# A change to a kernel

A Trainium2 kernel in Tile. Each change is traced through the code before it is run; then its result is given, and at the end why.

## The inputs

From the reference program:

~~~python
D_MODEL = 1024
BATCH = 1
SEQ = 512
DEPTH = 1
D_MIX = D_MODEL
D_CONV = 512
N_CONV_GROUPS = 8
CONV_WIDTH = 3
N_HEADS = 8
HEAD_DIM = 64
D_ATTN = N_HEADS * HEAD_DIM
D_IN = 3 * D_CONV + 3 * D_ATTN
MOBA_BLOCK = 256
MOBA_TOPK = 3
Q_CHUNK = 64
N_GROUPS = 4
EXPERTS_PER_GROUP = 8
N_EXPERTS = N_GROUPS * EXPERTS_PER_GROUP
TOP_K_INNER = 2
D_EXPERT = 512
DISPATCH_BLOCK = 256
PLE_DIM = 256
LN_EPS = 1e-5
DEEPNORM_ALPHA = (2 * DEPTH) ** 0.25
DEEPNORM_BETA = (8 * DEPTH) ** -0.25
kernel_name = "hymba_conv_moba_hmoe_deepnorm"
_drawn_inputs = setup_inputs
def setup_inputs(seed: int = 0) -> dict:
    key = jax.random.key(seed)
    ks = jax.random.split(key, 20)
    f32 = jnp.float32
    nrm = lambda k, shape, sc: jax.random.normal(k, shape, f32) * sc
    L = DEPTH
    return {
        "x": nrm(ks[0], (BATCH, SEQ, D_MODEL), 1.0),
        "p": nrm(ks[1], (DEPTH, BATCH, SEQ, PLE_DIM), 1.0),
        "w_in": nrm(ks[2], (L, D_MODEL, D_IN), D_MODEL ** -0.5),
        "w_conv": nrm(ks[3], (L, CONV_WIDTH, D_CONV), CONV_WIDTH ** -0.5),
        "w_out": nrm(ks[4], (L, D_MIX, D_MODEL), D_MIX ** -0.5 * DEEPNORM_BETA),
        "ln1_g": 1.0 + nrm(ks[5], (L, D_MODEL), 0.02),
        "ln1_b": nrm(ks[6], (L, D_MODEL), 0.02),
        "w_router_g": nrm(ks[7], (L, D_MODEL, N_GROUPS), D_MODEL ** -0.5),
        "b_router_g": nrm(ks[8], (L, N_GROUPS), 0.01),
        "w_router_e": nrm(ks[9], (L, D_MODEL, N_EXPERTS), D_MODEL ** -0.5),
        "b_router_e": nrm(ks[10], (L, N_EXPERTS), 0.01),
        "w_gate": nrm(ks[11], (L, N_EXPERTS, D_MODEL, D_EXPERT), D_MODEL ** -0.5),
        "w_up": nrm(ks[12], (L, N_EXPERTS, D_MODEL, D_EXPERT), D_MODEL ** -0.5),
        "w_down": nrm(ks[13], (L, N_EXPERTS, D_EXPERT, D_MODEL), D_EXPERT ** -0.5 * DEEPNORM_BETA),
        "w_ple_gate": nrm(ks[14], (L, D_MODEL, D_MODEL), D_MODEL ** -0.5),
        "w_ple_proj": nrm(ks[15], (L, PLE_DIM, D_MODEL), PLE_DIM ** -0.5 * DEEPNORM_BETA),
        "ln2_g": 1.0 + nrm(ks[16], (L, D_MODEL), 0.02),
        "ln2_b": nrm(ks[17], (L, D_MODEL), 0.02),
    }
def setup_inputs(seed=0):
    import zlib
    import numpy as np
    out = dict(_drawn_inputs(seed))
    spreads = {}
    factors = {'b_router_g': 21.743, 'b_router_e': 8.0, 'ln2_g': 8.181, 'ln2_b': 8.22}
    for name, (base, spread) in spreads.items():
        noise = np.random.default_rng([zlib.crc32(name.encode()), seed]).standard_normal(out[name].shape)
        drawn = base * np.exp(spread * noise) if base else spread * noise
        out[name] = __import__('jax').numpy.asarray(drawn.astype(out[name].dtype))
    for name, factor in factors.items():
        out[name] = (out[name] * factor).astype(out[name].dtype)
    return out
~~~

## The kernel

This version passes the check below. Parts that the changes do not touch are left out, as marked.

~~~python
from collections import deque
from contextlib import ExitStack
from functools import partial
import concourse.bass as bass
import concourse.tile as tile
from concourse import mybir
from concourse._compat import with_exitstack
F32 = mybir.dt.float32
F32R = mybir.dt.float32r
BF16 = mybir.dt.bfloat16
I32 = mybir.dt.int32
U32 = mybir.dt.uint32
AF = mybir.ActivationFunctionType
ALU = mybir.AluOpType
AX = mybir.AxisListType
P = 128
T = 512
NT = T // P
D = 1024
KD = D // P
NH = 8
HD = 64
NE = 32
EPG = 8
FE = 512
CAP = 64
NBLK = T // CAP
GE = 4
NG = NE // GE
NP = NE // 2
NR = 8 + NE
ALPHA = 2.0 ** 0.25
EPS = 1e-5
NEG = -1.0e30
SEL = 1024.0
N_SLOTS = 23
WARM = 9
AHEAD, AHEAD_R = {}, 1
PLE_EARLY, PLE = 1, {6: 3, 8: 3, 10: 3, 12: 3, 13: 1, 14: 2}
WEIGHTS = [1.5, 0, 1.5, 0] + [3, 1.5] + [0, 1.5, 0]
C_ID = 0
C_TRI = C_ID + P
C_MASK = C_TRI + P
C_IOTA = C_MASK + P
C_EIOTA = C_IOTA + CAP
C_GIOTA = C_EIOTA + NE
C_SMOD = C_GIOTA + NE
C_KEY = C_SMOD + 1
C_KE = C_KEY + (NBLK - 1) * NE
C_KO = C_KE + (NBLK - 1) * NE
C_END = C_KO + (NBLK - 1) * NE
class Big:
    def __init__(self, s, t):
        self.s, self.t = s, t
def quarter(t, i):
    return t[:, i * 512:(i + 1) * 512]
class Slots:
    def __init__(self, pool, n):
        self.pool, self.q, self.n = pool, deque(range(n)), 0
    def take(self, shape, dtype=F32):
        s = self.q.popleft()
        self.n += 1
        return Big(s, self.pool.tile(list(shape), dtype, tag=f"u{s}", name=f"big{self.n}"))
    def give(self, *bigs):
        for b in bigs:
            self.q.append(b.s)
    def left(self):
        return len(self.q)
@with_exitstack
def hybrid_moe_layer_kernel(ctx: ExitStack, tc: tile.TileContext, xT, xtok, pT, w_in, w_conv, w_out, ln1, w_r,
# ... lines 71 to 73 left out
    cpool = ctx.enter_context(tc.tile_pool(name="cpool", bufs=1))
    upool = ctx.enter_context(tc.tile_pool(name="upool", bufs=1))
    spool = ctx.enter_context(tc.tile_pool(name="spool", bufs=2))
    psum = ctx.enter_context(tc.tile_pool(name="psum", bufs=1, space=bass.MemoryType.PSUM))
    slots = Slots(upool, N_SLOTS)
    banks = {"mm": 2, "s": 3, "y": 2, "z": 1}
    def ps(tag):
        return psum.tile([P, 512], F32, tag=tag, name=f"ps_{tag}", bufs=banks[tag])
    def sm(name, shape, dtype=F32, bufs=2):
        return spool.tile(list(shape), dtype, tag=name, name=name, bufs=bufs)
    def split(hi, lo, raw):
        nc.scalar.copy(hi, raw)
        nc.vector.tensor_sub(lo, raw, hi.bitcast(F32))
    def split_parts(hi, lo, raw, n):
        a = hi.t.shape[1] // n
        for i in range(n):
            c = slice(i * a, (i + 1) * a)
            split(hi.t[:, c], lo.t[:, c], raw.t[:, c])
            if i == n - 1:
                slots.give(raw)
            yield
    def mm3(o, ah, al, bh, bl, first, last):
        nc.tensor.matmul(o, ah, bh, start=first, stop=False)
        nc.tensor.matmul(o, ah, bl, start=False, stop=False)
        nc.tensor.matmul(o, al, bh, start=False, stop=last)
# ... lines 99 to 101 left out
    def pump(reserve, ahead=99):
        while queue and slots.left() > reserve and len(loaded) < ahead and queue[0][0] not in closed:
            key, src, shape = queue.popleft()
            b = slots.take(shape)
            if callable(src):
                src(b.t)
            else:
                nc.sync.dma_start(b.t, src)
            loaded[key] = b
    wants, got = deque(), {}
    def claim(key, shape, dtype=F32, urgent=False):
        (wants.appendleft if urgent else wants.append)((key, shape, dtype))
    def serve(all_=True):
        while wants and slots.left():
            key, shape, dtype = wants.popleft()
            got[key] = slots.take(shape, dtype)
        if all_ and not wants:
            pump(0)
    def grab(key):
        if key not in got:
            serve(False)
        return got.pop(key)
    def need(key):
        while key not in loaded:
            pump(slots.left() - 1)
        return loaded.pop(key)
    cs = cpool.tile([P, C_END], F32, name="cs")
    wconv = cpool.tile([P, 4, 3], F32, name="wconv")
    wr = cpool.tile([P, KD, NR], F32, name="wr")
    br = cpool.tile([1, NR], F32, name="br")
    one1 = cpool.tile([1, P], F32, name="one1")
    ident = cs[:, C_ID:C_ID + P]
    iota = cs[:, C_IOTA:C_IOTA + CAP]
    eiota = cs[:, C_EIOTA:C_EIOTA + NE]
    giota = cs[:, C_GIOTA:C_GIOTA + NE]
    smod = cs[:, C_SMOD:C_SMOD + 1]
    identb = cpool.tile([P, P], BF16, name="identb")
    trib = cpool.tile([P, P], BF16, name="trib")
    maskb = cpool.tile([P, P], BF16, name="maskb")
    onesb = cpool.tile([P, P], BF16, name="onesb")
    lnc = cpool.tile([P, 4], F32, name="lnc")
    zerob = cpool.tile([P, P], BF16, name="zerob")
    nc.gpsimd.memset(onesb, 1.0)
    nc.gpsimd.memset(zerob, 0.0)
    nc.gpsimd.memset(one1, 1.0)
    nc.gpsimd.memset(lnc[:, 0:1], EPS)
    nc.gpsimd.memset(lnc[:, 3:4], EPS * D)
    nc.gpsimd.memset(lnc[:, 1:2], -0.5)
    nc.gpsimd.memset(lnc[:, 2:3], -1.0)
    warm = ps("z")
    for _ in range(WARM):
        nc.tensor.matmul(warm, zerob, onesb[:, 0:1].to_broadcast([P, 512]), start=True, stop=True)
# ... lines 154 to 157 left out
    for k, e in first:
        nc.sync.dma_start(xr[k // 4].t[:, k % 4:k % 4 + e - k], xT[:, k:e])
        nc.sync.dma_start(w0.t[:, k:e], w_in[order[0]][:, k:e])
    for c in order[1:]:
        queue.append((("w", c), w_in[c], [P, KD, 256]))
    pump(0, 2)
    nc.sync.dma_start(cs, cst)
    nc.sync.dma_start(wconv, w_conv)
    nc.sync.dma_start(wr, w_r)
    nc.sync.dma_start(br, b_r)
    for j in (2, 3):
        queue.append((("wo", j), w_out[j], [P, 2, D]))
    for j in range(2):
        queue.append((("x", j), xtok[j], [P, 2, D]))
    for j in (0, 1):
        queue.append((("wo", j), w_out[j], [P, 2, D]))
    queue.append((("ln1",), ln1.broadcast_to([P, 2 * D]), [P, 2 * D]))
    def load_half(n, h, q, t):
        for i in range(2):
            nc.sync.dma_start(t[:, i].rearrange("p (a n) -> p a n", a=2),
                              w_e[n, 8 + 2 * q + i][:, :, h * 512:(h + 1) * 512])
    def proj_part(t, c):
        return t[:, 1024 + (c % 2) * 512:1536 + (c % 2) * 512].rearrange("p (k n) -> p k n", k=2)
    def load_proj(t, c):
        nc.sync.dma_start(proj_part(t, c), w_pp[:, :, c * 256:(c + 1) * 256])
    def load_pq(t):
        nc.sync.dma_start(t[:, 0:2 * T].rearrange("p (k n) -> p k n", k=2), pT)
        load_proj(t, 0)
        load_proj(t, 1)
    tasks = {}
    for n in sorted(PLE):
        t = PLE_EARLY + sum(len(v) for v in tasks.values())
        tasks[n] = list(range(t, t + PLE[n]))
# ... lines 191 to 207 left out
    for k, e in first:
        a, b = k // 4, slice(k % 4, k % 4 + e - k)
        split(xh[a].t[:, b], xl[a].t[:, b], xr[a].t[:, b])
        split(wh.t[:, k:e], wl.t[:, k:e], w0.t[:, k:e])
    slots.give(*xr, w0)
    nc.gpsimd.tensor_copy(identb, ident)
    nc.gpsimd.tensor_copy(trib, cs[:, C_TRI:C_TRI + P])
    nc.gpsimd.tensor_copy(maskb, cs[:, C_MASK:C_MASK + P])
    heads = {}
    vt = slots.take([P, NT, FE])
    yah = slots.take([P, 4, T], F32R)
    yal = slots.take([P, 4, T], F32R)
    att = {}
    ybank = {}
    def head_tiles(half):
        u = [slots.take([P, 4 * T], F32R) for _ in range(3)]
        for h in range(4):
            heads[4 * half + h] = [quarter(u[i].t, h) for i in range(3)]
        heads[("u", half)] = u
    def put_q(hp, o):
        for h in range(2):
            r, z = slice(64 * h, 64 * h + 64), slice(64 - 64 * h, 128 - 64 * h)
            q = heads[2 * hp + h][0]
            nc.scalar.activation(q[r], o[r], AF.Copy, scale=HD ** -0.5)
            nc.vector.scalar_tensor_tensor(q[z], o[r], HD ** -0.5, q[r].bitcast(F32), op0=ALU.mult, op1=ALU.subtract)
    def put_k(hp, o):
        for h in range(2):
            r, z = slice(64 * h, 64 * h + 64), slice(64 - 64 * h, 128 - 64 * h)
            _, kh, kl = heads[2 * hp + h]
            nc.scalar.copy(kh[r], o[r])
            nc.scalar.copy(kh[z], o[r])
            nc.vector.tensor_sub(kl[r], o[r], kh[r].bitcast(F32))
            nc.vector.tensor_sub(kl[z], o[r], kh[r].bitcast(F32))
    def att_bufs(n):
        return [quarter(att[n].t, 2 * (n % 2) + h) for h in range(2)]
# ... lines 243 to 262 left out
    def att_turn(n):
        i = n % 4
        for h, p in enumerate(att_bufs(n)):
            t = ps("y")
            for j in range(i + 1):
                nc.tensor.transpose(t[:, j * P:(j + 1) * P], p[:, j * P:(j + 1) * P], ident)
            (nc.scalar.copy if h else nc.vector.tensor_copy)(p[:, 0:(i + 1) * P], t[:, 0:(i + 1) * P])
    def att_values(n):
        hp, i = divmod(n, 4)
        pts = att_bufs(n)
# ... lines 273 to 288 left out
    def att_step(limit):
        a, b, c = pos
        if a < limit:
            att_scores(a)
            pos[0] += 1
        if b < a - 1 or a == limit and b < a:
            att_turn(b)
            pos[1] += 1
        if c < b:
            att_values(c)
            pos[2] += 1
# ... lines 300 to 318 left out
    def load_wo(j):
        raw = need(("wo", j))
        woh[j], wol[j] = slots.take([P, 2, D], F32R), slots.take([P, 2, D], F32R)
        return split_parts(woh[j], wol[j], raw, 2)
    parts = deque()
    def step_pieces(i):
        for _ in range((2, 1, 1, 2)[i]):
            piece()
    def ready_chunk(ci):
        raw = need(("w", order[ci]))
        h, l = slots.take([P, KD, 256], F32R), slots.take([P, KD, 256], F32R)
        ready[ci] = (h, l)
        return split_parts(h, l, raw, 4)
    def piece():
        while parts:
            try:
                return next(parts[0])
            except StopIteration:
                parts.popleft()
# ... lines 338 to 402 left out
    def project(tt, half, yh, yl, js):
        o = ps("mm")
        ts, cs_ = slice(tt * P, (tt + 1) * P), slice(half * 512, (half + 1) * 512)
        for k in range(4):
            j, r = js[k // 2], k % 2
            mm3(o, yh.t[:, k, ts], yl.t[:, k, ts], woh[j].t[:, r, cs_], wol[j].t[:, r, cs_], k == 0, k == 3)
        return o
    xres = [need(("x", j)) for j in range(2)]
    def row(tt, half=None):
        t = xres[tt // 2].t[:, tt % 2]
        return t if half is None else t[:, half * 512:(half + 1) * 512]
    for tt in range(NT):
# ... lines 415 to 422 left out
    def norm(t, st, g, b):
        mv, rs = sm("mv", [P, 2]), sm("rs", [P, 1])
        nc.vector.bn_aggr(mv, st)
        nc.gpsimd.tensor_tensor(rs, mv[:, 1:2], lnc[:, 0:1], op=ALU.add)
        nc.gpsimd.tensor_tensor(rs, rs, lnc[:, 1:2], op=ALU.pow)
        nc.vector.scalar_tensor_tensor(t, t, mv[:, 0:1], g, op0=ALU.subtract, op1=ALU.mult)
        nc.vector.scalar_tensor_tensor(t, t, rs, b, op0=ALU.mult, op1=ALU.add)
# ... lines 430 to 433 left out
    rm = cpool.tile([P, NT, NE], F32, name="rm")
    rmb = cpool.tile([P, NT, NE], BF16, name="rmb")
    mb = cpool.tile([P, NT, NE], BF16, name="mb")
    wtok = cpool.tile([P, NT, NE], F32, name="wtok")
    def mix_row(tt):
        st = sm("st", [P, 2, 6])
        for half in range(2):
            o = project(tt, half, ych, ycl, (0, 1))
            r = row(tt, half)
            nc.vector.tensor_add(r, r, o)
            nc.vector.bn_stats(st[:, half], r)
        norm(row(tt), st, ln1t.t[:, 0:D], ln1t.t[:, D:2 * D])
    def turn_row(tt):
        t = row(tt)
        for q in range(2):
            o = ps("y")
            for k in range(4):
                c = 4 * q + k
                nc.tensor.transpose(o[:, k * P:(k + 1) * P], t[:, c * P:(c + 1) * P], ident)
            (nc.vector.tensor_copy if tt == NT - 1 and q else nc.scalar.copy)(
                x1T[tt // 2].t[:, 4 * q:4 * q + 4, (tt % 2) * P:(tt % 2 + 1) * P], o.rearrange("p (k n) -> p k n", k=4))
        h, l = x1h[tt // 2].t[:, tt % 2], x1l[tt // 2].t[:, tt % 2]
        nc.scalar.copy(h, t)
        nc.gpsimd.tensor_sub(l, t, h.bitcast(F32))
        if tt % 2:
            slots.give(xres[tt // 2])
    def logits(tt):
        o = ps("s")
        hs = [slice(i * CAP, (i + 1) * CAP) for i in range(2)]
        for h in hs:
            nc.tensor.matmul(o[h, 0:NR], one1[:, h], br, start=True, stop=False)
        for k in range(KD):
            for i, h in enumerate(hs):
                c = (tt % 2) * P + i * CAP
                nc.tensor.matmul(o[h, 0:NR], x1T[tt // 2].t[:, k, c:c + CAP], wr[:, k], start=False, stop=(k == KD - 1))
        return o
    wsp = cpool.tile([P, NT, NE, 2], F32R, name="wsp")
    lgs = cpool.tile([P, NT, 4], F32, name="lgs")
    gtop = cpool.tile([P, NT, 8], F32, name="gtop")
    etop = cpool.tile([P, NT, 8], F32, name="etop")
    jf = cpool.tile([P, NT, 2], F32, name="jf")
    m1 = cpool.tile([P, NT, NE], F32, name="m1")
    def route(tt, o):
        i8, gf, le, j8 = sm("i8", [P, 8], U32), sm("gf", [P, 1]), sm("le", [P, NE]), sm("j8", [P, 8], U32)
        nc.vector.max(gtop[:, tt], o[:, 0:8])
        nc.vector.max_index(i8, gtop[:, tt], o[:, 0:8])
        nc.vector.tensor_copy(gf, i8[:, 0:1])
        nc.vector.tensor_scalar(le, giota, gf, NEG, op0=ALU.not_equal, op1=ALU.mult)
        nc.vector.tensor_add(le, le, o[:, 8:NR])
        nc.vector.max(etop[:, tt], le)
        nc.vector.max_index(j8, etop[:, tt], le)
        nc.vector.tensor_copy(jf[:, tt], j8[:, 0:2])
        nc.vector.tensor_scalar(m1[:, tt], eiota, jf[:, tt, 0:1], None, op0=ALU.is_equal)
        nc.vector.scalar_tensor_tensor(mb[:, tt], eiota, jf[:, tt, 1:2], m1[:, tt], op0=ALU.is_equal, op1=ALU.add)
        nc.vector.tensor_copy(lgs[:, tt], o[:, 0:4])
    def token_weights():
# ... lines 490 to 494 left out
        yield
        w2 = sm("w2", [P, 2, NT], bufs=1)
        nc.vector.tensor_reduce(sg, eg, axis=AX.X, op=ALU.add)
        nc.vector.scalar_tensor_tensor(sg, dl, 1.0, sg, op0=ALU.add, op1=ALU.mult)
        nc.vector.reciprocal(w2[:, 0], sg)
        nc.vector.tensor_mul(w2[:, 1], w2[:, 0], dl)
        nc.vector.tensor_sub(wtok, mb, m1)
        nc.vector.tensor_mul(wtok, wtok, w2[:, 1, :, None].to_broadcast([P, NT, NE]))
        nc.vector.tensor_mul(m1, m1, w2[:, 0, :, None].to_broadcast([P, NT, NE]))
        nc.vector.tensor_add(wtok, wtok, m1)
        nc.vector.tensor_copy(wsp[:, :, :, 0], wtok)
        nc.vector.tensor_sub(wsp[:, :, :, 1], wtok, wsp[:, :, :, 0].bitcast(F32))
        yield
    def rank(tt):
        r = ps("s")
        nc.tensor.matmul(r[:, 0:NE], trib, mb[:, tt], start=True, stop=(tt == 0))
        for t2 in range(tt):
            nc.tensor.matmul(r[:, 0:NE], onesb, mb[:, t2], start=False, stop=(t2 == tt - 1))
        nc.vector.scalar_tensor_tensor(rm[:, tt], mb[:, tt], SEL, r[:, 0:NE], op0=ALU.mult, op1=ALU.add)
        nc.vector.tensor_scalar(rmb[:, tt], rm[:, tt], -SEL, None, op0=ALU.add)
    ple = {}
    def halve(key, raw):
        yield (key, 1)
        ple[key] = hi, lo = [grab((key, i)) for i in range(2)]
        yield from split_parts(hi, lo, raw, 2)
    def ple_start():
        for j in range(2):
            for i in range(2):
                claim((("x", j), i), [P, KD, 2 * P], F32R)
            yield from halve(("x", j), x1T[j])
    def ple_chunk(c):
        for i in range(2):
            claim((("pg", c), i), [P, KD, 256], F32R)
        yield (("pg", c), 1)
        yield from halve(("pg", c), ple["raw"] if c == 0 else need(("pg", c)))
    def ple_task(n):
        c, tt = divmod(n, NT)
        if n == 0:
            ple["pq"], ple["raw"] = need(("pq",)), need(("pg", 0))
        pq = ple["pq"].t
        cc, ts = slice(c * 256, (c + 1) * 256), slice((tt % 2) * P, (tt % 2 + 1) * P)
        o = ps("s")
        if n < PLE_EARLY:
            for k in range(KD):
                nc.tensor.matmul(o[:, 0:256], x1T[tt // 2].t[:, k, ts], ple["raw"].t[:, k], start=(k == 0), stop=(k == KD - 1))
                if k % 2:
                    yield 0.9
        else:
            (xh, xl), (gh, gl) = ([b.t for b in ple[key]] for key in (("x", tt // 2), ("pg", c)))
            for k in range(KD):
                mm3(o[:, 0:256], xh[:, k, ts], xl[:, k, ts], gh[:, k], gl[:, k], k == 0, k == KD - 1)
                if k % 2:
                    yield 0.65
        for k in range(2):
            nc.tensor.matmul(o[:, 256:512], pq[:, k * T + tt * P:k * T + (tt + 1) * P], proj_part(pq, c)[:, k],
                             start=(k == 0), stop=(k == 1))
        if tt == 3:
            slots.give(*ple["pg", c])
            if c < 2:
                load_proj(pq, c + 2)
            if c == 3:
                slots.give(ple["pq"], *(b for j in range(2) for b in ple["x", j]))
        yield 0.4
        s = sm("ps", [P, 256])
        nc.scalar.activation(s, o[:, 0:256], AF.Sigmoid)
        nc.vector.tensor_mul(s, s, o[:, 256:512])
        yield 0.01
        r = row(tt)[:, cc]
        nc.gpsimd.tensor_tensor(r, r, s, op=ALU.add)
        yield 0.01
    def gather_piece(xe, pt, k, n):
        o = ps("s")
        for i, (tt, src) in enumerate((tt, s) for tt in range(NT) for s in (x1h, x1l)):
            nc.tensor.matmul(o[:, 0:n], src[tt // 2].t[:, tt % 2, k * P:(k + 1) * P], pt[:, tt],
                             start=(i == 0), stop=(i == 2 * NT - 1))
        (nc.scalar.copy if k % 2 else nc.vector.tensor_copy)(xe[:, k], o[:, 0:n])
    def slot_weights(ws, sel, wcol, n):
        o = ps("z")
        for tt in range(NT):
            nc.tensor.matmul(o[0:n * CAP, 0:2 * n], sel(tt), wcol(tt), start=(tt == 0), stop=(tt == NT - 1))
        for i in range(n):
            r = slice(i * CAP, (i + 1) * CAP)
            nc.vector.tensor_reduce(ws[r, 0:1], o[r, 2 * i:2 * i + 2], axis=AX.X, op=ALU.add)
    pts, xe, wsl = {}, {}, {}
    def select(g, tts=range(NT)):
        if tts[0] == 0:
            xe[g] = grab(("xe", g)) if g else slots.take([P, KD, GE, CAP])
            wsl[g] = [sm("wsl", [P, 1], bufs=6) for _ in range(2)]
            if g % 2 == 0:
                pts[g // 2] = grab(("pts", g)) if g else slots.take([P, NT, 2 * GE, CAP], F32R)
        b = pts[g // 2]
        hs = slice((g % 2) * GE, (g % 2 + 1) * GE)
        for tt in tts:
            nc.vector.tensor_tensor(b.t[:, tt, hs], iota[:, None, :].to_broadcast([P, GE, CAP]),
                                    rm[:, tt, g * GE:(g + 1) * GE, None].to_broadcast([P, GE, CAP]), op=ALU.is_equal)
    def group_weights(g, q):
        b = pts[g // 2]
        r, c = (g % 2) * GE + 2 * q, g * GE + 2 * q
        slot_weights(wsl[g][q], lambda tt: b.t[:, tt, r:r + 2].rearrange("p e s -> p (e s)"),
                     lambda tt: wsp[:, tt, c:c + 2].rearrange("p e h -> p (e h)"), 2)
    def gather_first(tts, banks4=None):
        n = GE * CAP
        o = banks4
        if o is None:
            o = [ps("mm") for _ in range(2)] + [ps("y") for _ in range(2)]
            for b in o:
                nc.tensor.matmul(b, zerob, onesb[:, 0:1].to_broadcast([P, 512]), start=True, stop=False)
        for k in range(KD):
            d = o[k // 2][:, (k % 2) * n:(k % 2 + 1) * n]
            for tt in tts:
                pt = pts[0].t[:, tt, 0:GE].rearrange("p e s -> p (e s)")
                for s in (x1h, x1l):
                    nc.tensor.matmul(d, s[tt // 2].t[:, tt % 2, k * P:(k + 1) * P], pt,
                                     start=False, stop=(k % 2 == 1 and tt == NT - 1 and s is x1l))
            if k % 2 and tts[-1] == NT - 1:
                (nc.scalar.copy if k % 4 == 3 else nc.vector.tensor_copy)(
                    xe[0].t[:, k - 1:k + 1].rearrange("p k e s -> p (k e s)"), o[k // 2])
        return o
    def gather_group(g):
        b = pts[g // 2]
        hs = (g % 2) * GE
        for k in range(KD):
            gather_piece(xe[g].t.rearrange("p k e s -> p k (e s)"),
                         b.t[:, :, hs:hs + GE].rearrange("p t e s -> p t (e s)"), k, GE * CAP)
            if k % 4 == 3:
                group_weights(g, k // 4)
            if k == KD - 1 and g % 2:
                slots.give(pts.pop(g // 2))
            yield 0.9
    def step(gen, n):
        for _ in range(n):
            next(gen, None)
    def until(gen, n):
        for _ in range(n):
            yield next(gen)
    def first_weights():
        for q in range(2):
            group_weights(0, q)
            yield 0.9
    for tt in range(3):
        mix_row(tt)
    turn_row(0)
# ... lines 637 to 641 left out
    for tt in (1, 2):
# ... lines 643 to 650 left out
    for tt in range(3):
# ... lines 652 to 666 left out
    def place(t, cols, n):
        o = ps("s")
        m = n * CAP
        for tt in range(NT):
            for i in range(n):
                nc.tensor.matmul(o[i * CAP:(i + 1) * CAP, tt * P:(tt + 1) * P],
                                 cols(tt)[:, i:i + 1].to_broadcast([P, CAP]), identb, start=True, stop=True)
        nc.vector.tensor_scalar(t[0:m], o[0:m], smod[0:m], None, op0=ALU.is_equal)
    def gate_up(o, k, xs, ws):
        for a in range(2):
            for i, (x, w) in enumerate(zip(xs, ws)):
                nc.tensor.matmul(o[a][i * CAP:(i + 1) * CAP], x, w[:, a * FE:(a + 1) * FE],
                                 start=(k == 0), stop=(k == KD - 1))
    def swiglu(h, o, ws, n):
        m = n * CAP
        nc.scalar.activation(h[0:m], o[0][0:m], AF.Sigmoid)
        nc.vector.tensor_mul(h[0:m], h[0:m], o[0][0:m])
        nc.vector.scalar_tensor_tensor(h[0:m], h[0:m], ws[0:m, 0:1], o[1][0:m], op0=ALU.mult, op1=ALU.mult)
    def turn_hidden(h, n):
        m = n * CAP
        o = ps("z")
        for f in range(4):
            nc.tensor.transpose(o[:, f * m:(f + 1) * m], h[0:m, f * P:(f + 1) * P], ident[0:m, 0:m])
        ht = sm("ht", [P, 4, P], bufs=1)
        nc.scalar.copy(ht[:, :, 0:m], o[:, 0:4 * m].rearrange("p (f n) -> p f n", f=4))
        return ht
    def down(o, f, ht, ws):
        for h in range(2):
            for i, w in enumerate(ws):
                r = slice(i * CAP, (i + 1) * CAP)
                nc.tensor.matmul(o[h][r], ht[:, f, r], w[:, h * 512:(h + 1) * 512], start=(f == 0), stop=(f == 3))
    def halves(y, h):
        return [quarter(y, 2 * h + i) for i in range(2)]
    def split_out(y, o, n):
        m = n * CAP
        nc.scalar.copy(y[0][0:m], o[0:m])
        nc.vector.tensor_sub(y[1][0:m], o[0:m], y[0][0:m].bitcast(F32))
    def scatter(tt, h, pt, y, n, first=False, total=None):
        m = n * CAP
        o = ps("s")
        for i in range(2):
            nc.tensor.matmul(o, pt[0:m, tt * P:(tt + 1) * P], y[i][0:m], start=(i == 0), stop=(i == 1))
        r = row(tt, h)
        if first:
            hs = slice(h * 512, (h + 1) * 512)
            nc.vector.scalar_tensor_tensor(r, x1h[tt // 2].t[:, tt % 2, hs].bitcast(F32), ALPHA, o, op0=ALU.mult,
                                           op1=ALU.add)
            nc.vector.scalar_tensor_tensor(r, x1l[tt // 2].t[:, tt % 2, hs].bitcast(F32), ALPHA, r, op0=ALU.mult,
                                           op1=ALU.add)
        elif total is None:
            nc.vector.tensor_add(r, r, o)
        else:
            nc.vector.scalar_tensor_tensor(r, o, 1.0, r, op0=ALU.mult, op1=ALU.add, accum_out=total)
    keys = cpool.tile([P, NBLK - 1, NE], F32, name="keys")
    nxi = cpool.tile([P, 1], I32, name="nxi")
    def count_blocks():
        cnt = ps("z")
        for tt in range(NT):
            nc.tensor.matmul(cnt[:, 0:NE], onesb, mb[:, tt], start=(tt == 0), stop=(tt == NT - 1))
        for b in range(1, NBLK):
            nc.vector.tensor_scalar(keys[:, b - 1], cnt[:, 0:NE], float(CAP * b), None, op0=ALU.is_gt)
        nx = sm("nx", [P, 1])
        nc.vector.tensor_reduce(nx, keys, axis=AX.XY, op=ALU.add)
        nc.vector.tensor_copy(nxi, nx)
    def overflow():
        nv = nc.values_load(nxi[0:1, 0:1], min_val=0, max_val=2 * T // CAP - 1)
        with tc.If(nv > 0):
            kv = cs[:, C_KEY:C_KEY + (NBLK - 1) * NE].rearrange("p (b e) -> p b e", e=NE)
            ke = cs[:, C_KE:C_KE + (NBLK - 1) * NE].rearrange("p (b e) -> p b e", e=NE)
            ko = cs[:, C_KO:C_KO + (NBLK - 1) * NE].rearrange("p (b e) -> p b e", e=NE)
            nc.vector.tensor_mul(keys, keys, kv)
            own = list(slots.q)
            ws, wb, tb = own[0:3]
            with tc.For_i(0, nv) as _:
                tab = upool.tile([P, 4 * T], F32, tag=f"u{tb}", name="tab")
                top = sm("top", [P, 1])
                hv = quarter(tab, 0)[:, 0:(NBLK - 1) * NE].rearrange("p (b e) -> p b e", e=NE)
                tv = quarter(tab, 0)[:, 256:256 + (NBLK - 1) * NE].rearrange("p (b e) -> p b e", e=NE)
                nc.vector.tensor_reduce(top, keys, axis=AX.XY, op=ALU.max)
# ... lines 746 to 754 left out
                pi = sm("pi", [P, 2], I32)
                nc.vector.tensor_scalar(pi[:, 1:2], ei, 1, None, op0=ALU.bitwise_and)
                nc.vector.tensor_scalar(pi[:, 0:1], ei, 1, None, op0=ALU.logical_shift_right)
                pv = nc.values_load(pi[0:1, 0:1], min_val=0, max_val=NP - 1)
                sv = nc.values_load(pi[0:1, 1:2], min_val=0, max_val=1)
                one, io = sm("one", [P, NE]), sm("io", [P, CAP])
                nc.vector.tensor_scalar(one, eiota, ef, None, op0=ALU.is_equal)
                nc.vector.tensor_scalar(io, iota, of, None, op0=ALU.add)
                tm = quarter(tab, 1)[:, 0:NT * NE].rearrange("p (t e) -> p t e", t=NT)
                rc, wc, rcb = sm("rc", [P, NT]), sm("wc", [P, NT]), sm("rcb", [P, NT], BF16)
                wc2 = sm("wc2", [P, NT, 2], F32R)
                bone = one[:, None, :].to_broadcast([P, NT, NE])
# ... lines 767 to 773 left out
                work = upool.tile([P, 4 * T], F32R, tag=f"u{wb}", name="work")
# ... lines 775 to 785 left out
                for u in range(4):
                    t = upool.tile([P, 2, D], F32, tag=f"u{ws}", name="wo")
# ... lines 788 to 795 left out
                for u in range(2):
                    t = upool.tile([P, 2, D], F32, tag=f"u{ws}", name="wo")
# ... lines 798 to 802 left out
                for half in range(2):
                    split_out(y, o[half], 1)
                    for tt in range(NT):
                        scatter(tt, half, pt, y, 1)
    fills, spare = deque(), [0.0]
    def add(cost, gen, front=False):
        (fills.appendleft if front else fills.append)((cost, gen))
    def fill(share):
        spare[0] += share * sum(c for c, _ in fills)
        while fills and spare[0] > 0:
            c, gen = fills[0]
            try:
                d = next(gen)
                spare[0] -= d
                fills[0] = (max(c - d, 0.01), gen)
            except StopIteration:
                fills.popleft()
        spare[0] = min(spare[0], 1.0)
    def drain():
        while fills:
            for _ in fills.popleft()[1]:
                pass
    chores, lack = deque(), [None]
    def chore():
        while chores and (lack[0] is None or lack[0] in got):
            try:
                lack[0] = next(chores[0])
                return True
            except StopIteration:
                chores.popleft()
        return False
    places = {}
    def place_pair(n):
        places[n] = t = sm("pt", [P, T], F32R, bufs=1)
        place(t, lambda tt: rmb[:, tt, 2 * n:2 * n + 2], 2)
        yield 0.3
    def scatter_pair(n, y, *bufs):
        pt = places.pop(n)
        for tt in range(NT):
            for h in range(2):
                if n == 0 and h == 0 and tt % 2 == 0:
                    xres[tt // 2] = grab(("acc", tt // 2))
                scatter(tt, h, pt, halves(y, h), 2, n == 0)
                if (tt, h) == (NT - 1, 1):
                    slots.give(*bufs)
                yield 0.45
    scat = None
    for n in range(NP):
# ... lines 851 to 853 left out
        def pace():
            w = WEIGHTS[point[0]:]
            if w[0]:
                fill(w[0] / sum(w))
            point[0] += 1
        if n == 2:
            count_blocks()
        if n == NP - 1:
            overflow()
            closed.clear()
            pump(0)
        if n == 0:
            add(1.8, first_weights())
        if scat is not None:
            add(3.6, scat)
        if n == 1:
            add(0.01, early[0])
            if PLE_EARLY > 1:
                add(2.2, early[1])
        add(0.3, place_pair(n))
        ahead = r == AHEAD.get(g, AHEAD_R) and g + 1 < NG
        if ahead:
            claim(("xe", g + 1), [P, KD, GE, CAP])
            if g % 2:
                claim(("pts", g + 1), [P, NT, 2 * GE, CAP], F32R)
        for t in tasks.get(n, []):
            add(3.5, ple_task(t))
        if n + 1 == min(tasks):
            chores.append(ple_start())
            chores.append(ple_chunk(0))
        for t in tasks.get(n + 1, []):
            if t % NT == 0:
                chores.append(ple_chunk(t // NT))
        chore()
        for k in range(KD):
# ... lines 889 to 894 left out
                add(7.7, gather_group(g + 1))
            if k > 0:
                chore()
            if k % 2:
                pace()
        h = sm("hw", [P, FE], bufs=1)
        swiglu(h, o, wsl[g][r], 2)
        pace()
        ht = turn_hidden(h, 2)
# ... lines 904 to 922 left out
        for h in range(2):
            split_out(halves(y.t, h), o[h], 2)
        scat = scatter_pair(n, y.t, y)
        while chore():
            pass
        if r == 1:
            drain()
            slots.give(xe.pop(g))
    n, o, y = NP - 1, [ps("y") for _ in range(2)], slots.take([P, 4 * T], F32R)
    pt = places.pop(n)
    total = sm("total", [P, NT, 2], bufs=1)
    for h in range(2):
# ... lines 935 to 951 left out
    def stats(tt):
        scatter(tt, 1, pt, halves(y.t, 1), 2, total=total[:, tt, 1:2])
        nm, rs = zs[tt] = tuple(sm(f"{v}{tt}", [P, 1], bufs=1) for v in ("nm", "rs"))
        nc.vector.tensor_scalar(nm, total[:, tt, 0:1], total[:, tt, 1:2], -1.0 / D, op0=ALU.add, op1=ALU.mult)
        nc.scalar.activation(sq.t, row(tt), AF.Square, bias=nm, accum_out=rs)
        nc.gpsimd.tensor_tensor(rs, rs, lnc[:, 3:4], op=ALU.add)
        nc.gpsimd.tensor_tensor(rs, rs, lnc[:, 1:2], op=ALU.pow)
        if tt < 2:
            nc.gpsimd.tensor_tensor(nm, nm, rs, op=ALU.mult)
    def scaled(tt):
        nm, rs = zs[tt]
        nc.scalar.activation(row(tt), row(tt), AF.Identity, bias=nm, scale=rs)
    def finish(tt):
        t = row(tt)
        nc.vector.tensor_mul(t, t, g2)
        n = D - 512 * tt
        nc.gpsimd.tensor_tensor(t[:, 0:n], t[:, 0:n], b2[:, 0:n], op=ALU.add)
        nc.sync.dma_start(out[tt * P:(tt + 1) * P, 0:n], t[:, 0:n])
    def centre(tt):
        nc.vector.scalar_tensor_tensor(dev.t[:, tt - 2], row(tt), zs[tt][0], g2, op0=ALU.add, op1=ALU.mult)
    def shift(tt):
        t = dev.t[:, tt - 2]
        for h in range(2):
            c = slice(h * 512, (h + 1) * 512)
            nc.vector.scalar_tensor_tensor(t[:, c], t[:, c], zs[tt][1], b2[:, c], op0=ALU.mult, op1=ALU.add)
            nc.sync.dma_start(out[tt * P:(tt + 1) * P, c], t[:, c])
    for tt in range(3):
# ... lines 979 to 983 left out
    centre(3)
    finish(0)
    shift(2)
    finish(1)
    shift(3)
    nc.vector.tensor_add(row(1, 1), row(1, 1), b2[:, 512:D])
    nc.sync.dma_start(out[P:2 * P, 512:D], row(1, 1))
def _constants(np):
    c = np.zeros((P, C_END), np.float32)
    c[:, C_ID:C_ID + P] = np.eye(P)
    c[:, C_TRI:C_TRI + P] = np.triu(np.ones((P, P)), 1)
    c[:, C_MASK:C_MASK + P] = np.triu(np.ones((P, P)), 1) * NEG
    c[:, C_IOTA:C_IOTA + CAP] = np.arange(CAP) + SEL
    c[:, C_EIOTA:C_EIOTA + NE] = np.arange(NE)
    c[:, C_GIOTA:C_GIOTA + NE] = np.arange(NE) // EPG
    c[:, C_SMOD] = np.arange(P) % CAP
    n = (NBLK - 1) * NE
    c[:, C_KEY:C_KEY + n] = n - np.arange(n)
    c[:, C_KE:C_KE + n] = np.arange(n) % NE
    c[:, C_KO:C_KO + n] = (np.arange(n) // NE + 1) * CAP
    return c
def _layout(np, inputs):
    a = {k: np.asarray(v) for k, v in inputs.items()}
    def rows(m):
        return m.reshape(m.shape[0] // P, P, *m.shape[1:]).swapaxes(0, 1)
# ... lines 1009 to 1030 left out
def kernel(**inputs):
# ... lines 1032 to 1038 left out
    for name, a in _layout(_np, inputs).items():
        a = _np.ascontiguousarray(a)
        arrays[f"in_{name}_dram"] = a
        args.append(nc.dram_tensor(f"in_{name}_dram", a.shape, _mybir.dt.from_np(a.dtype), kind="ExternalInput").ap())
    o = nc.dram_tensor("out_0_dram", (T, D), F32, kind="ExternalOutput").ap()
# ... lines 1044 to 1048 left out
~~~

## The check

Each version is built for the chip and then run in the instruction-level simulator with its race detector on. The run must end, and the outputs must be finite and agree with the reference within bounds. A version can fail by a data race, a semaphore race, a deadlock, NaN or inf, wrong values, a read of memory that it has not written, or a refusal by the build. The simulator fills memory that was never written with NaN and refuses most reads of bytes that still belong to an earlier tile. Tile gives a tile its slot at its first write; tiles of one tag take their slots in the order in which the code first writes them, while other ready work may be reordered; a deadlock over slots is found when the kernel is built.

## Change 1, to the kernel above

~~~diff
--- before.py
+++ after.py
@@ -33,19 +33,20 @@
 EPS = 1e-5
 NEG = -1.0e30
 SEL = 1024.0
-N_SLOTS = 23
+N_SLOTS = 24
 WARM = 9
 AHEAD, AHEAD_R = {}, 1
-PLE_EARLY, PLE = 1, {6: 3, 8: 3, 10: 3, 12: 3, 13: 1, 14: 2}
-WEIGHTS = [1.5, 0, 1.5, 0] + [3, 1.5] + [0, 1.5, 0]
+PLE_EARLY, PLE = 1, {6: 4, 8: 2, 9: 1, 10: 3, 12: 2, 14: 3}
+WEIGHTS = [1.5, 0, 1.5, 0] + [5, 2.5] + [0, 1, 0]
 C_ID = 0
-C_TRI = C_ID + P
-C_MASK = C_TRI + P
-C_IOTA = C_MASK + P
+C_IOTA = C_ID + P
 C_EIOTA = C_IOTA + CAP
 C_GIOTA = C_EIOTA + NE
 C_SMOD = C_GIOTA + NE
-C_KEY = C_SMOD + 1
+C_ALL = C_SMOD + 1
+C_TRI = C_ALL
+C_MASK = C_TRI + P
+C_KEY = C_MASK + P
 C_KE = C_KEY + (NBLK - 1) * NE
 C_KO = C_KE + (NBLK - 1) * NE
 C_END = C_KO + (NBLK - 1) * NE
@@ -125,11 +126,11 @@
         while key not in loaded:
             pump(slots.left() - 1)
         return loaded.pop(key)
-    cs = cpool.tile([P, C_END], F32, name="cs")
+    cs = cpool.tile([P, C_ALL], F32, name="cs")
     wconv = cpool.tile([P, 4, 3], F32, name="wconv")
-    wr = cpool.tile([P, KD, NR], F32, name="wr")
-    br = cpool.tile([1, NR], F32, name="br")
-    one1 = cpool.tile([1, P], F32, name="one1")
+    wr = sm("pt", [P, T], bufs=1)[:, 0:KD * NR].rearrange("p (k n) -> p k n", k=KD)
+    tm = sm("hw", [P, FE], bufs=1)[:, 0:2 * P]
+    br = cpool.tile([P, NR], F32, name="br")
     ident = cs[:, C_ID:C_ID + P]
     iota = cs[:, C_IOTA:C_IOTA + CAP]
     eiota = cs[:, C_EIOTA:C_EIOTA + NE]
@@ -143,7 +144,6 @@
     zerob = cpool.tile([P, P], BF16, name="zerob")
     nc.gpsimd.memset(onesb, 1.0)
     nc.gpsimd.memset(zerob, 0.0)
-    nc.gpsimd.memset(one1, 1.0)
     nc.gpsimd.memset(lnc[:, 0:1], EPS)
     nc.gpsimd.memset(lnc[:, 3:4], EPS * D)
     nc.gpsimd.memset(lnc[:, 1:2], -0.5)
@@ -161,10 +161,11 @@
     for c in order[1:]:
         queue.append((("w", c), w_in[c], [P, KD, 256]))
     pump(0, 2)
-    nc.sync.dma_start(cs, cst)
+    nc.sync.dma_start(cs, cst[:, 0:C_ALL])
+    nc.sync.dma_start(tm, cst[:, C_TRI:C_KEY])
     nc.sync.dma_start(wconv, w_conv)
     nc.sync.dma_start(wr, w_r)
-    nc.sync.dma_start(br, b_r)
+    nc.sync.dma_start(br, b_r.broadcast_to([P, NR]))
     for j in (2, 3):
         queue.append((("wo", j), w_out[j], [P, 2, D]))
     for j in range(2):
@@ -211,8 +212,8 @@
         split(wh.t[:, k:e], wl.t[:, k:e], w0.t[:, k:e])
     slots.give(*xr, w0)
     nc.gpsimd.tensor_copy(identb, ident)
-    nc.gpsimd.tensor_copy(trib, cs[:, C_TRI:C_TRI + P])
-    nc.gpsimd.tensor_copy(maskb, cs[:, C_MASK:C_MASK + P])
+    nc.gpsimd.tensor_copy(trib, tm[:, 0:P])
+    nc.gpsimd.tensor_copy(maskb, tm[:, P:2 * P])
     heads = {}
     vt = slots.take([P, NT, FE])
     yah = slots.take([P, 4, T], F32R)
@@ -434,7 +435,6 @@
     rm = cpool.tile([P, NT, NE], F32, name="rm")
     rmb = cpool.tile([P, NT, NE], BF16, name="rmb")
     mb = cpool.tile([P, NT, NE], BF16, name="mb")
-    wtok = cpool.tile([P, NT, NE], F32, name="wtok")
     def mix_row(tt):
         st = sm("st", [P, 2, 6])
         for half in range(2):
@@ -461,7 +461,7 @@
         o = ps("s")
         hs = [slice(i * CAP, (i + 1) * CAP) for i in range(2)]
         for h in hs:
-            nc.tensor.matmul(o[h, 0:NR], one1[:, h], br, start=True, stop=False)
+            nc.tensor.matmul(o[h, 0:NR], ident[:, h], br, start=True, stop=False)
         for k in range(KD):
             for i, h in enumerate(hs):
                 c = (tt % 2) * P + i * CAP
@@ -472,7 +472,7 @@
     gtop = cpool.tile([P, NT, 8], F32, name="gtop")
     etop = cpool.tile([P, NT, 8], F32, name="etop")
     jf = cpool.tile([P, NT, 2], F32, name="jf")
-    m1 = cpool.tile([P, NT, NE], F32, name="m1")
+    m1 = sm("hw", [P, FE], bufs=1)[:, 0:NT * NE].rearrange("p (t e) -> p t e", t=NT)
     def route(tt, o):
         i8, gf, le, j8 = sm("i8", [P, 8], U32), sm("gf", [P, 1]), sm("le", [P, NE]), sm("j8", [P, 8], U32)
         nc.vector.max(gtop[:, tt], o[:, 0:8])
@@ -498,6 +498,7 @@
         nc.vector.scalar_tensor_tensor(sg, dl, 1.0, sg, op0=ALU.add, op1=ALU.mult)
         nc.vector.reciprocal(w2[:, 0], sg)
         nc.vector.tensor_mul(w2[:, 1], w2[:, 0], dl)
+        wtok = sm("ht", [P, 4, P], bufs=1)[:, 0].rearrange("p (t e) -> p t e", t=NT)
         nc.vector.tensor_sub(wtok, mb, m1)
         nc.vector.tensor_mul(wtok, wtok, w2[:, 1, :, None].to_broadcast([P, NT, NE]))
         nc.vector.tensor_mul(m1, m1, w2[:, 0, :, None].to_broadcast([P, NT, NE]))
@@ -527,6 +528,7 @@
             claim((("pg", c), i), [P, KD, 256], F32R)
         yield (("pg", c), 1)
         yield from halve(("pg", c), ple["raw"] if c == 0 else need(("pg", c)))
+    held_bank = [False]
     def ple_task(n):
         c, tt = divmod(n, NT)
         if n == 0:
@@ -540,6 +542,7 @@
                 if k % 2:
                     yield 0.9
         else:
+            held_bank[0] = True
             (xh, xl), (gh, gl) = ([b.t for b in ple[key]] for key in (("x", tt // 2), ("pg", c)))
             for k in range(KD):
                 mm3(o[:, 0:256], xh[:, k, ts], xl[:, k, ts], gh[:, k], gl[:, k], k == 0, k == KD - 1)
@@ -555,10 +558,11 @@
             if c == 3:
                 slots.give(ple["pq"], *(b for j in range(2) for b in ple["x", j]))
         yield 0.4
-        s = sm("ps", [P, 256])
+        s = sm("ps", [P, 256], bufs=1)
         nc.scalar.activation(s, o[:, 0:256], AF.Sigmoid)
         nc.vector.tensor_mul(s, s, o[:, 256:512])
-        yield 0.01
+        held_bank[0] = False
+        yield 0.2
         r = row(tt)[:, cc]
         nc.gpsimd.tensor_tensor(r, r, s, op=ALU.add)
         yield 0.01
@@ -587,11 +591,25 @@
         for tt in tts:
             nc.vector.tensor_tensor(b.t[:, tt, hs], iota[:, None, :].to_broadcast([P, GE, CAP]),
                                     rm[:, tt, g * GE:(g + 1) * GE, None].to_broadcast([P, GE, CAP]), op=ALU.is_equal)
-    def group_weights(g, q):
-        b = pts[g // 2]
-        r, c = (g % 2) * GE + 2 * q, g * GE + 2 * q
-        slot_weights(wsl[g][q], lambda tt: b.t[:, tt, r:r + 2].rearrange("p e s -> p (e s)"),
-                     lambda tt: wsp[:, tt, c:c + 2].rearrange("p e h -> p (e h)"), 2)
+    def group_weights(g):
+        b, n = pts[g // 2], GE * CAP
+        hs = slice((g % 2) * GE, (g % 2 + 1) * GE)
+        o = ps("z")
+        for tt in range(NT):
+            nc.tensor.matmul(o[0:2 * GE, 0:n], wsp[:, tt, g * GE:(g + 1) * GE].rearrange("p e h -> p (e h)"),
+                             b.t[:, tt, hs].rearrange("p e s -> p (e s)"), start=(tt == 0), stop=(tt == NT - 1))
+        wr_ = sm("w8", [P, 256], bufs=1)
+        nc.scalar.copy(wr_[0:2 * GE, 0:n], o[0:2 * GE, 0:n])
+        yield 0.45
+        o = ps("z")
+        for q in range(2):
+            nc.tensor.transpose(o[:, q * 2 * GE:(q + 1) * 2 * GE], wr_[0:2 * GE, q * P:(q + 1) * P],
+                                ident[0:2 * GE, 0:2 * GE])
+        for q in range(2):
+            for i in range(2):
+                r, c = slice(i * CAP, (i + 1) * CAP), q * 2 * GE + 2 * (2 * q + i)
+                nc.vector.tensor_reduce(wsl[g][q][r, 0:1], o[r, c:c + 2], axis=AX.X, op=ALU.add)
+        yield 0.05
     def gather_first(tts, banks4=None):
         n = GE * CAP
         o = banks4
@@ -616,21 +634,17 @@
         for k in range(KD):
             gather_piece(xe[g].t.rearrange("p k e s -> p k (e s)"),
                          b.t[:, :, hs:hs + GE].rearrange("p t e s -> p t (e s)"), k, GE * CAP)
-            if k % 4 == 3:
-                group_weights(g, k // 4)
-            if k == KD - 1 and g % 2:
-                slots.give(pts.pop(g // 2))
             yield 0.9
+        for d in group_weights(g):
+            yield d
+        if g % 2:
+            slots.give(pts.pop(g // 2))
     def step(gen, n):
         for _ in range(n):
             next(gen, None)
     def until(gen, n):
         for _ in range(n):
             yield next(gen)
-    def first_weights():
-        for q in range(2):
-            group_weights(0, q)
-            yield 0.9
     for tt in range(3):
         mix_row(tt)
     turn_row(0)
@@ -717,26 +731,35 @@
             nc.vector.tensor_add(r, r, o)
         else:
             nc.vector.scalar_tensor_tensor(r, o, 1.0, r, op0=ALU.mult, op1=ALU.add, accum_out=total)
-    keys = cpool.tile([P, NBLK - 1, NE], F32, name="keys")
+    cnt = cpool.tile([P, NE], F32, name="cnt")
     nxi = cpool.tile([P, 1], I32, name="nxi")
+    def find_blocks(keys):
+        for b in range(1, NBLK):
+            nc.vector.tensor_scalar(keys[:, b - 1], cnt, float(CAP * b), None, op0=ALU.is_gt)
     def count_blocks():
-        cnt = ps("z")
+        o = ps("z")
         for tt in range(NT):
-            nc.tensor.matmul(cnt[:, 0:NE], onesb, mb[:, tt], start=(tt == 0), stop=(tt == NT - 1))
-        for b in range(1, NBLK):
-            nc.vector.tensor_scalar(keys[:, b - 1], cnt[:, 0:NE], float(CAP * b), None, op0=ALU.is_gt)
+            nc.tensor.matmul(o[:, 0:NE], onesb, mb[:, tt], start=(tt == 0), stop=(tt == NT - 1))
+        nc.vector.tensor_copy(cnt, o[:, 0:NE])
+        keys = sm("hw", [P, FE], bufs=1)[:, 0:(NBLK - 1) * NE].rearrange("p (b e) -> p b e", e=NE)
+        find_blocks(keys)
         nx = sm("nx", [P, 1])
         nc.vector.tensor_reduce(nx, keys, axis=AX.XY, op=ALU.add)
         nc.vector.tensor_copy(nxi, nx)
     def overflow():
         nv = nc.values_load(nxi[0:1, 0:1], min_val=0, max_val=2 * T // CAP - 1)
         with tc.If(nv > 0):
-            kv = cs[:, C_KEY:C_KEY + (NBLK - 1) * NE].rearrange("p (b e) -> p b e", e=NE)
-            ke = cs[:, C_KE:C_KE + (NBLK - 1) * NE].rearrange("p (b e) -> p b e", e=NE)
-            ko = cs[:, C_KO:C_KO + (NBLK - 1) * NE].rearrange("p (b e) -> p b e", e=NE)
+            own = list(slots.q)
+            ws, wb, tb, kb = own[0:4]
+            kt = upool.tile([P, 4 * T], F32, tag=f"u{kb}", name="kt")
+            n = (NBLK - 1) * NE
+            nc.sync.dma_start(kt[:, 0:3 * n], cst[:, C_KEY:C_END])
+            kv, ke, ko, keys = (kt[:, i * n:(i + 1) * n].rearrange("p (b e) -> p b e", e=NE) for i in range(4))
+            find_blocks(keys)
             nc.vector.tensor_mul(keys, keys, kv)
-            own = list(slots.q)
-            ws, wb, tb = own[0:3]
+            wtok = kt[:, 1024:1024 + NT * NE].rearrange("p (t e) -> p t e", t=NT)
+            nc.vector.tensor_add(wtok, wsp[:, :, :, 0].bitcast(F32), wsp[:, :, :, 1].bitcast(F32))
+            one, io = kt[:, 1536:1536 + NE], kt[:, 1600:1600 + CAP]
             with tc.For_i(0, nv) as _:
                 tab = upool.tile([P, 4 * T], F32, tag=f"u{tb}", name="tab")
                 top = sm("top", [P, 1])
@@ -757,7 +780,6 @@
                 nc.vector.tensor_scalar(pi[:, 0:1], ei, 1, None, op0=ALU.logical_shift_right)
                 pv = nc.values_load(pi[0:1, 0:1], min_val=0, max_val=NP - 1)
                 sv = nc.values_load(pi[0:1, 1:2], min_val=0, max_val=1)
-                one, io = sm("one", [P, NE]), sm("io", [P, CAP])
                 nc.vector.tensor_scalar(one, eiota, ef, None, op0=ALU.is_equal)
                 nc.vector.tensor_scalar(io, iota, of, None, op0=ALU.add)
                 tm = quarter(tab, 1)[:, 0:NT * NE].rearrange("p (t e) -> p t e", t=NT)
@@ -804,24 +826,34 @@
                     split_out(y, o[half], 1)
                     for tt in range(NT):
                         scatter(tt, half, pt, y, 1)
-    fills, spare = deque(), [0.0]
-    def add(cost, gen, front=False):
-        (fills.appendleft if front else fills.append)((cost, gen))
+    lanes, done, spare = (deque(), deque()), [0.0, 0.0], [0.0]
+    def add(cost, gen, lane=1):
+        lanes[lane].append((cost, gen))
+    def rest(lane):
+        return sum(c for c, _ in lanes[lane])
+    def advance(lane):
+        c, gen = lanes[lane][0]
+        try:
+            d = next(gen)
+            lanes[lane][0] = (max(c - d, 0.01), gen)
+            done[lane] += d
+            return d
+        except StopIteration:
+            lanes[lane].popleft()
+            return 0.0
+    def any_piece():
+        if held_bank[0]:
+            return advance(1)
+        share = [done[i] / (done[i] + rest(i)) if lanes[i] else 2.0 for i in range(2)]
+        return advance(0 if share[0] <= share[1] else 1)
     def fill(share):
-        spare[0] += share * sum(c for c, _ in fills)
-        while fills and spare[0] > 0:
-            c, gen = fills[0]
-            try:
-                d = next(gen)
-                spare[0] -= d
-                fills[0] = (max(c - d, 0.01), gen)
-            except StopIteration:
-                fills.popleft()
+        spare[0] += share * (rest(0) + rest(1))
+        while (lanes[0] or lanes[1]) and spare[0] > 0:
+            spare[0] -= any_piece()
         spare[0] = min(spare[0], 1.0)
     def drain():
-        while fills:
-            for _ in fills.popleft()[1]:
-                pass
+        while lanes[0] or lanes[1]:
+            any_piece()
     chores, lack = deque(), [None]
     def chore():
         while chores and (lack[0] is None or lack[0] in got):
@@ -862,23 +894,23 @@
             overflow()
             closed.clear()
             pump(0)
-        if n == 0:
-            add(1.8, first_weights())
+        first_weights = group_weights(0) if n == 0 else iter(())
         if scat is not None:
-            add(3.6, scat)
+            add(3.6, scat, 0)
         if n == 1:
             add(0.01, early[0])
             if PLE_EARLY > 1:
                 add(2.2, early[1])
-        add(0.3, place_pair(n))
+        add(0.3, place_pair(n), 0)
+        done[:] = [0.0, 0.0]
         ahead = r == AHEAD.get(g, AHEAD_R) and g + 1 < NG
         if ahead:
-            claim(("xe", g + 1), [P, KD, GE, CAP])
+            claim(("xe", g + 1), [P, KD, GE, CAP], F32, True)
             if g % 2:
-                claim(("pts", g + 1), [P, NT, 2 * GE, CAP], F32R)
+                claim(("pts", g + 1), [P, NT, 2 * GE, CAP], F32R, True)
         for t in tasks.get(n, []):
             add(3.5, ple_task(t))
-        if n + 1 == min(tasks):
+        if n + 2 == min(tasks):
             chores.append(ple_start())
             chores.append(ple_chunk(0))
         for t in tasks.get(n + 1, []):
@@ -895,6 +927,8 @@
                 add(7.7, gather_group(g + 1))
             if k > 0:
                 chore()
+            if k in (2, 4):
+                next(first_weights, None)
             if k % 2:
                 pace()
         h = sm("hw", [P, FE], bufs=1)
@@ -925,6 +959,8 @@
         scat = scatter_pair(n, y.t, y)
         while chore():
             pass
+        if n == NP - 2:
+            drain()
         if r == 1:
             drain()
             slots.give(xe.pop(g))
@@ -966,7 +1002,8 @@
         nc.vector.tensor_mul(t, t, g2)
         n = D - 512 * tt
         nc.gpsimd.tensor_tensor(t[:, 0:n], t[:, 0:n], b2[:, 0:n], op=ALU.add)
-        nc.sync.dma_start(out[tt * P:(tt + 1) * P, 0:n], t[:, 0:n])
+    def store(tt, a, b):
+        nc.sync.dma_start(out[tt * P:(tt + 1) * P, a:b], row(tt)[:, a:b])
     def centre(tt):
         nc.vector.scalar_tensor_tensor(dev.t[:, tt - 2], row(tt), zs[tt][0], g2, op0=ALU.add, op1=ALU.mult)
     def shift(tt):
@@ -984,10 +1021,12 @@
     centre(3)
     finish(0)
     shift(2)
+    store(0, 0, D)
     finish(1)
     shift(3)
+    store(1, 0, 512)
     nc.vector.tensor_add(row(1, 1), row(1, 1), b2[:, 512:D])
-    nc.sync.dma_start(out[P:2 * P, 512:D], row(1, 1))
+    store(1, 512, D)
 def _constants(np):
     c = np.zeros((P, C_END), np.float32)
     c[:, C_ID:C_ID + P] = np.eye(P)
~~~

### Trace

1. Hunks in order.
- Constants: `N_SLOTS` 24, new `PLE` and `WEIGHTS`, and `C_TRI`/`C_MASK` move behind `C_ALL`.
- Setup: `cs` shrinks. `wr` moves to tag `pt`, `tm` to tag `hw`, `br` becomes 128 rows, and `one1` goes.
- `m1` moves to tag `hw`, `wtok` to tag `ht`. The bias matmul uses `ident`.
- `ple_task`: `held_bank`, and `ps` gets one buffer.
- `group_weights`: one matmul chain, a copy to `w8`, two transposes, four reduces.
- `count_blocks` and `overflow`: `cnt` is kept, `keys` is rebuilt in `kt`, a fourth slot is used.
- Fills become two lanes. Urgent claims, an earlier PLE split, a drain at pair 14, stores split off.

2. Constants. `C_IOTA`=128, `C_EIOTA`=192, `C_GIOTA`=224, `C_SMOD`=256, `C_ALL`=257, `C_MASK`=385, `C_KEY`=513, `C_END`=1185. `cst[:, C_TRI:C_KEY]` is 256 columns, the width of `tm`; its halves go to `trib` and `maskb`. `_constants` fills by name. Consistent.

3. Does SBUF hold it? The Trainium skill's SBUF page gives about 208 KiB usable, about 212,800 bytes. Slots take 24*8192=196608.
- Printed cpool, rounded to 32: cs 1056, wconv 64, br 160, five bf16 tiles 1280, lnc 32, rm 512, rmb 256, mb 256, wsp 1024, lgs 64, gtop 128, etop 128, jf 32, cnt 128, nxi 32, which is 5152.
- spool: pt, hw and ht 6144, ps 1024, w8 1024, small tiles about 1664, which is 9856.
- Total 211616, leaving about 1,200.
- The same sum before: 188416+12448+10624=211488, leaving about 1,300. Growth is 128 bytes. The left-out small tiles fitted in about 1,300 and would have to lie in the last 128 to break. Small risk.

4. Bias. `nc.tensor.matmul(o[h, 0:NR], ident[:, h], br, ...)`: row m of the output is sum over k of ident[k,m]*br[k], so br[m], and every row of `br` is the broadcast bias. K is 128 on both operands, `cs` and `br` are loaded before. Values are the same.

5. Do shared one-buffer tags form a cycle? Tag `pt`: `wr` is written by DMA and last read in the logits of tile 3; `place_pair(0)` needs all four `rmb`, so it is traced later. Tag `hw`: `tm` is read by two GpSimd copies, then `m1` from `route(0)`, then `h` of pair 0. `m1` must finish before `swiglu`. In the old code the first `pace()` at k=1 already read `wsp`, which `token_weights` writes after its last read of `m1`; so `m1` ends before k=1. Tag `ht`: `wtok` is last read for `wsp`, before `turn_hidden(0)`. No later tile is written between. Closed for the printed lines.

6. New weights. Lhs `wsp[:, tt, g*GE:(g+1)*GE]` flattens to 8 columns, rhs is 256 columns, out is `o[0:8, 0:256]`, row 2e+h, column 64e'+s. The chain starts at tt=0 and stops at 3, alone in bank `z`. ScalarE copies PSUM to SBUF, legal. Transpose q writes 128 rows by 8 columns at 8q. For q=1, i=1: rows 64..127 are expert 3, and c=8+2*3=14, its hi and lo pair. For q=0, i=0: c=0. Right. The fp32 transposes write disjoint columns and nothing accumulates, so cleared bits do no harm.

7. Is it ready in time? For n=0, `next(first_weights, None)` runs at k=2 (matmuls, copy) and k=4 (transposes, reduces), before `swiglu`. For later groups `gather_group` yields both parts, `pts` is given afterwards, and `drain()` at r==1 finishes it. The first `z` tile is read out before the yield, so `turn_hidden` and `count_blocks` may take the bank.

8. Lanes at n=1: could `early[0]` add into a row not yet written? `done` is zero, both shares are 0, and `share[0] <= share[1]` picks lane 0: `scatter(0, 0)` grabs `("acc", 0)` and writes row 0 columns 0..511 with `first`. Then lane 1 has the smaller share and `early[0]` adds to `row(0)[:, 0:256]`, task 0, c=0, tt=0. Those columns are just written. The order is tight and holds. The remaining seven first scatters touch other halves or rows. The other tasks begin at n=6, after the drain at n=1.

9. Lane 0 keeps scatter(n-1) before place(n), so `places.pop` and the single `pt` buffer follow each other. At n=15 `drain()` produces `places[15]` before the final pop. A leftover `place_pair(0)` would still be ahead of scatter 0.

10. Can a held `s` bank wedge TensorE? A long task sets `held_bank[0] = True` in the same call that writes `o`, and `any_piece` then returns only `advance(1)`, whose head is that same generator, until the Sigmoid and multiply are issued. No other filler takes an `s` tile between. The division by `done + rest` is safe, costs being floored at 0.01. Task 0 has no flag, but formerly waited behind eight scatters; it now waits behind fewer.

11. Task lists: 6:[1..4], 8:[5,6], 9:[7], 10:[8..10], 12:[11,12], 14:[13..15]; 16 in all with the early one. Chunk chores: 1 at n=5, 2 at n=9, 3 at n=11. Does chunk 1 find slots at n=5? Rough holdings: x1h/x1l 4, rows 2, pts 1, xe 2, pq 1, x splits 4, pg0 2, y about 2, so 18 of 24. Two halves and a raw leave three for weights. That is tight, and the lines placing PLE loads in the queue and calling `serve` are left out, so whether `ple["pg", 1]` exists when task 4 starts cannot be fully proven. Task 4 comes after task 3, which frees pg0. Residual risk.

12. `overflow` takes `own[0:4]`. At n=15: x1h/x1l 4, rows 2, xe 1, y 1, twelve weight slots (four for gate/up and two for down per expert) make 20, leaving 4. PLE tiles are gone because of `if n == NP - 2: drain()`, placed before n=15. Enough, exactly.

13. Inside it: the DMA fills `kt[:, 0:672]`; `find_blocks` writes `keys` at 672..895 from `cnt`, written at n=2. `wtok` is at 1024..1151, rebuilt as hi plus lo; `one` at 1536..1567, `io` at 1600..1663. All disjoint, all written before use. `kt` comes from a free slot, and `pump(0)` takes slots only afterwards. `count_blocks` puts its own `keys` in `hw` between `h` of pairs 1 and 2, then reduces it; no cycle.

14. Tail. `finish(0)` covers D columns, `store(0, 0, D)` the same; `finish(1)` covers 512, `store(1, 0, 512)`, then the upper half after its add. All of `out` is still written.

15. Weighing. No certain fault appears. The riskiest new access is the early add at n=1, closed by `share[0] <= share[1]` with `done` reset. What remains is slot supply around pairs 5 and 6 and 128 bytes of space, either of which would show at the build. The forecast is a pass.

Verdict before the run: it passes the check (chance of passing: 85 in 100).

### Result

The version passed the check.

## Why change 1 passed

A near version read memory that it had not written, or went out of bounds:

~~~text
RuntimeError: Attempt to read data for sbuf tensor wsl_2160 (id: 199) accessed memory that's uninitialized
~~~

From that version to this one:

~~~diff
--- before.py
+++ after.py
@@ -37,6 +37,6 @@
 WARM = 9
 AHEAD, AHEAD_R = {}, 1
-PLE_EARLY, PLE = 1, {6: 3, 8: 3, 10: 3, 12: 3, 13: 1, 14: 2}
-WEIGHTS = [1.5,0,1.5,0] + [3, 1.5] + [0,1.5,0]
+PLE_EARLY, PLE = 1, {6: 4, 8: 2, 9: 1, 10: 3, 12: 2, 14: 3}
+WEIGHTS = [1.5, 0, 1.5, 0] + [5, 2.5] + [0, 1, 0]
 C_ID = 0
 C_IOTA = C_ID + P
@@ -895,6 +895,5 @@
             closed.clear()
             pump(0)
-        if n == 0:
-            add(0.5, group_weights(0))
+        first_weights = group_weights(0) if n == 0 else iter(())
         if scat is not None:
             add(3.6, scat, 0)
@@ -907,10 +906,10 @@
         ahead = r == AHEAD.get(g, AHEAD_R) and g + 1 < NG
         if ahead:
-            claim(("xe", g + 1), [P, KD, GE, CAP])
+            claim(("xe", g + 1), [P, KD, GE, CAP], F32, True)
             if g % 2:
-                claim(("pts", g + 1), [P, NT, 2 * GE, CAP], F32R)
+                claim(("pts", g + 1), [P, NT, 2 * GE, CAP], F32R, True)
         for t in tasks.get(n, []):
             add(3.5, ple_task(t))
-        if n + 1 == min(tasks):
+        if n + 2 == min(tasks):
             chores.append(ple_start())
             chores.append(ple_chunk(0))
@@ -929,4 +928,6 @@
             if k > 0:
                 chore()
+            if k in (2, 4):
+                next(first_weights, None)
             if k % 2:
                 pace()
@@ -1002,5 +1003,6 @@
         n = D - 512 * tt
         nc.gpsimd.tensor_tensor(t[:, 0:n], t[:, 0:n], b2[:, 0:n], op=ALU.add)
-        nc.sync.dma_start(out[tt * P:(tt + 1) * P, 0:n], t[:, 0:n])
+    def store(tt, a, b):
+        nc.sync.dma_start(out[tt * P:(tt + 1) * P, a:b], row(tt)[:, a:b])
     def centre(tt):
         nc.vector.scalar_tensor_tensor(dev.t[:, tt - 2], row(tt), zs[tt][0], g2, op0=ALU.add, op1=ALU.mult)
@@ -1020,8 +1022,10 @@
     finish(0)
     shift(2)
+    store(0, 0, D)
     finish(1)
     shift(3)
+    store(1, 0, 512)
     nc.vector.tensor_add(row(1, 1), row(1, 1), b2[:, 512:D])
-    nc.sync.dma_start(out[P:2 * P, 512:D], row(1, 1))
+    store(1, 512, D)
 def _constants(np):
     c = np.zeros((P, C_END), np.float32)
~~~

The delicate place is the first use of `wsl[0][0]`: `swiglu(h, o, wsl[g][r], 2)` at n=0 reads it, and only the reduces in the second part of `group_weights(0)` write it. This version takes both parts outside the lanes. `if k in (2, 4): next(first_weights, None)` issues matmuls and copy at k=2, then transposes and reduces at k=4, before `swiglu`.

The near version had `add(0.5, group_weights(0))` in lane 1, beside `place_pair(0)` at 0.3 in lane 0. Assuming `point` starts each pair at 0 (left out), its first pace adds 1.5/9 of 0.8, about 0.13. The tie in `any_piece` goes to lane 0, and the yield of 0.3 leaves `spare` near -0.17. At k=5, 1.5/7.5 of 0.51 brings it to about -0.06; k=3 and k=7 have weight 0. So nothing of `group_weights(0)` is issued before `swiglu`, matching the message about `wsl_2160`. With the new `WEIGHTS` alone the same count still stays negative.

The older kernel was protected by cost and order: `add(1.8, first_weights())` came first in the single queue. Its first pace gave 0.35, which ran `group_weights(0, 0)`.

The rule comes from code and message: Tile orders a read only after writes already issued.

On a chip. No chip run of this version is shown, and a pass in the simulator leaves that open.

The trace in hindsight. Step 7 decided it: both parts of `first_weights` run at k=2 and k=4, "before `swiglu`". The last step ranked the early add at n=1 above it, though the near version broke at `wsl`.

The space sum recounts to 211616 after and 211488 before, and the PLE lists hold 15 tasks, 16 with the early one.

Step 5 rests on left-out lines for `token_weights` and its calls. Step 11 guesses slot holdings. Step 12's "Enough, exactly" assumes x1h/x1l are still held at n=15, which the printed lines do not show. The pass settles that space and slot supply suffice for the build, but not the exact counts.

To carry over. When work moves into a paced filler queue, run the budget by hand for the first iteration, with costs, weights and tie rule, and check that each producer is issued before the fixed line that reads its result.
